# A change to a kernel

A Trainium2 kernel in raw Bass. Each change is traced through the code before it is run; then its result is given, and at the end why.

## The inputs

From the reference program:

~~~python
D_MODEL = 1024
BATCH = 1
SEQ = 512
DEPTH = 2
DEC_BATCH = 8
DEC_SEQ = 4
PAST_LEN = 4096
PAGE_SIZE = 128
N_MIXERS = 2
N_MLA_LAYERS = (DEPTH + 1) // 2
N_SWA_LAYERS = DEPTH // 2
RMS_EPS = 1e-6
ROPE_THETA = 10000.0
Q_BLOCK = 128
MLA_HEADS = 8
Q_LORA = 384
KV_LORA = 256
QK_NOPE = 128
QK_ROPE = 64
V_HEAD = 128
MLA_ROW = KV_LORA + QK_ROPE
MLA_SCALE = 1.0 / math.sqrt(QK_NOPE + QK_ROPE)
SWA_HEADS = 16
SWA_KV_HEADS = 4
SWA_GROUP = SWA_HEADS // SWA_KV_HEADS
SWA_HEAD_DIM = 64
WINDOW = 128
SWA_SCALE = 1.0 / math.sqrt(SWA_HEAD_DIM)
N_GROUPS = 4
EXPERTS_PER_GROUP = 8
N_EXPERTS = N_GROUPS * EXPERTS_PER_GROUP
TOP_K_IN_GROUP = 2
D_FF_EXPERT = 512
MOE_BLOCK = 128
kernel_name = 'hybrid_mla_swa_hmoe_step'
~~~

The reference program's inputs, by name, type and shape:

~~~text
x_prompt: float32 [1, 512, 1024]
x_sample: float32 [8, 4, 1024]
cache_mla: float32 [1, 320, 128, 320]
cache_swa_kv: float32 [1, 8, 128, 2, 4, 64]
page_table: int32 [8, 32]
norm_mix: float32 [2, 1024]
norm_ffn: float32 [2, 1024]
norm_final: float32 [1024]
mla_w_a: float32 [1, 1024, 704]
mla_q_norm: float32 [1, 384]
mla_wq_b: float32 [1, 384, 1536]
mla_kv_norm: float32 [1, 256]
mla_wkv_b: float32 [1, 256, 2048]
mla_wo: float32 [1, 1024, 1024]
swa_wqkv: float32 [1, 1024, 1536]
swa_bqkv: float32 [1, 1536]
swa_sinks: float32 [1, 16]
swa_wo: float32 [1, 1024, 1024]
swa_bo: float32 [1, 1024]
moe_w_group: float32 [2, 1024, 4]
moe_b_group: float32 [2, 4]
moe_w_expert: float32 [2, 1024, 32]
moe_b_expert: float32 [2, 32]
moe_w_gate: float32 [2, 32, 1024, 512]
moe_w_up: float32 [2, 32, 1024, 512]
moe_w_down: float32 [2, 32, 512, 1024]
~~~

## The kernel

This version passes the check below. Parts that the changes do not touch are left out, as marked.

~~~python
from contextlib import ExitStack
import concourse.bass as bass
from concourse import mybir
F32 = mybir.dt.float32
I32 = mybir.dt.int32
U32 = mybir.dt.uint32
ALU = mybir.AluOpType
ACT = mybir.ActivationFunctionType
X = mybir.AxisListType.X
XY = mybir.AxisListType.XY
P = 128
D = 1024
KD = D // P
SEQ, NB, NT = 512, 8, 4
NS = NB * NT
PT = SEQ // P
TILES = PT + 1
TOK = SEQ + NS
QL, CL, DR = 384, 256, 64
ROW = CL + DR
H, DN = 8, 128
# ... lines 22 to 27 stand in the diff
UNITS = H * PT
PIECES, BY_ACT, BY_DVE = 9, 4, 5
AT_STEP = ((0, 1), (2,), (3,), (4,), (5,), (6,), (7,), (8,))
SH, SKV, SD = 16, 4, 64
SG = SH // SKV
SUNITS = SH // 2
WIN = 128
SWA_SCALE = 1.0 / SD ** 0.5
QKV = (SH + 2 * SKV) * SD
NE, NG, EG = 32, 4, 8
FF = 512
KF = FF // P
BLK = 64
MORE = (TOK + BLK - 1) // BLK - 1
LIST = 2 * TOK // BLK + 1
FAR = 4096.0
EPS = 1e-6
NEG = -1e30
AHEAD = 2
LOOK = 3
FETCHES = NE
EARLY = 2
INTO = (EARLY, FETCHES // 2)
MADE = NE // 2 - EARLY
SAVES = ((TILES + 1) // 2, TILES // 2)
STORES = NE // 2 + 1
DMA = 16
SUMS_SWA = (TILES, TILES + 1)
ROOT_MOE = (0, 7)
ROOT_SWA = (5, 6)
ROOT_END = 12
SLOTS = 3
LOADS = tuple(sum((2 - e) % SLOTS == s for e in range(NE)) for s in range(SLOTS))
LOGITS = ((6, 7), (2, 4))
NORMED = (None, 0, None, TILES)
BACKS = (2, 2, 1)
OUT_MM = (("wo_mm", TILES + 1), ("wlong_mm", 23))
LAST_FIRST = (0, 1, 2, PT, PT - 1)
EVENTS = {
    "pool": "moe_done z_clear bo_added",
    "vector": """x_pad meansq h_ready hTb a_ms rows_ready cT_ready kv_dve qr_ready
        nm_ready o_m_ready wuk_dve qlat_ready nms_ready
        olat_ready oTs_ready wo_added lg_ready gsub_ready esub_ready sel_ready nb_ready
# ... lines 71 to 75 left out
    "tensor": """hT_mm a_mm rowsT_mm q_mm swap_mm s_mm pT_mm o_mm oT_mm wuk_mm qlat_mm
        qk_mm new_mm pv_mm oc_mm oTs_mm wo_mm lg_mm rank_mm pre_mm
        listrow_mm idx_mm gu_mm ht_mm d_mm xt_mm
        qrep_mm pT_s_mm pTn_mm""",
}
LATER = {
    "wlong_ev": ("nm_ready", UNITS),
    "qkr_ready": ("kv_dve", BY_DVE * PAIRS),
    "wk_ev": ("qr_ready", PAIRS),
    "wscore_ev": ("pT_m_ready", UNITS),
    "wp_norm": ("o_m_ready", UNITS),
    "kb_dve": ("olat_ready", 1),
    "zpT_dve": ("nms_ready", PARTS + 1),
    "wq_ev": ("q_act", BY_ACT * PAIRS),
    "wexp": ("p_ready", UNITS),
    "wpT_ev": ("oT_act", H),
    "woT_ev": ("kv_act", 0),
    "kb_act": ("wuk_act", 3),
    "zexp": ("p_s_ready", PARTS + 1),
    "wlong_mm": ("s_mm", UNITS),
    "wk_mm": ("q_mm", PIECES * PAIRS),
    "wq_mm": ("swap_mm", 0),
    "wscore_mm": ("pT_mm", UNITS),
    "wpT_mm": ("o_mm", UNITS),
    "wpv_mm": ("oT_mm", 0),
    "kb_mm": ("wuk_mm", 4),
    "z_mm": ("new_mm", 1),
    "sum_mm": ("s_mm", UNITS + 23),
    "page_mm": ("a_mm", TILES),
    "direct_ready": ("a_ms", TILES),
    "first_mm": ("rowsT_mm", TILES),
    "first_act": ("cqT_ready", TILES),
    "first_dve": ("cT_ready", TILES),
    "third_pages0": ("w_a_in", 1),
    "third_pages1": ("w_a_late_in", 1),
    "fourth_pages0": ("consts_in", 1),
    "fourth_pages1": ("mlaconst_in", 10),
}
# ... lines 114 to 120 stand in the diff
POOLS = TRANSFERS["pool"].split()
MORE_EVENTS = """more_marks more_idx_mm more_idx_cv more_xt_mm more_xeT more_gu_mm more_silu more_hid more_ht_mm
    more_hidT more_d_mm more_y0 more_y1 more_done"""
MORE_TRANSFERS = "more_weights more_gather0 more_gather1 more_scatter0 more_scatter1"
def slot_of(e):
    return (2 - e) % SLOTS
def cols(start, size):
    return slice(start, start + size) if isinstance(start, int) else bass.ds(start, size)
def rows_of(T):
    return NS if isinstance(T, int) and T == PT else P
class Arena:
    def __init__(self, mem, start, end):
        self.mem, self.at, self.end = mem, start, end
    def take(self, *shape, dt=F32):
        n = 1
        for size in shape:
            n *= size
        v = self.mem[:, self.at:self.at + n]
        self.at += n
        assert self.at <= self.end, (self.at, self.end)
        if dt is not F32:
            v = v.bitcast(dt)
        if len(shape) == 2:
            v = v.rearrange("p (a b) -> p a b", a=shape[0])
        elif len(shape) == 3:
            v = v.rearrange("p (a b c) -> p a b c", a=shape[0], b=shape[1])
        elif len(shape) == 4:
            v = v.rearrange("p (a b c d) -> p a b c d", a=shape[0], b=shape[1], c=shape[2])
        return v
def build(nc, a, o):
    with ExitStack() as ctx:
        WORDS = 53200
        mem = ctx.enter_context(nc.sbuf_tensor("mem", [P, WORDS], F32))
        ps = ctx.enter_context(nc.psum_tensor("ps", [P, 8, 512], F32))
        sig = {}
        for names in (*EVENTS.values(), *TRANSFERS.values()):
# ... lines 157 to 163 left out
        def happened(name, k):
            return k + AHEAD + (LATER[name][1] if name in LATER else 0)
        def landed(name, k):
            base, before = LATER.get(name, (name, 0))
            return (k + before if base in POOLS else k + before + AHEAD) * DMA
# ... lines 169 to 182 left out
        before = keep.take(P)
# ... lines 184 to 221 left out
        wo_m = over.take(KD, D)
# ... lines 223 to 225 left out
        m.at = max(m.at, work)
        oT = m.take(H, TOK)
# ... lines 228 to 234 left out
        causal = m.take(SEQ)
        ams = m.take(8)
        qnS = m.take(H, NS)
# ... lines 238 to 241 left out
        def pair_buffers():
            return m.take(SEQ), [m.take(SEQ) for _ in range(2)], [m.take(SEQ) for _ in range(2)], m.take(PT, 2 * DN)
# ... lines 244 to 251 left out
        p_m = [m.take(SEQ) for _ in range(2)]
# ... lines 253 to 259 left out
        wuk = x[:, 0:2 * H * DN].rearrange("p (k h n) -> p k h n", k=2, h=H)
        wukT = x[:, 2 * H * DN:4 * H * DN].rearrange("p (h k c) -> p h k c", h=H, k=2)
        o_s = [None, s.take(NB, CL)]
# ... lines 263 to 267 left out
        wuv = keysT[1][:, 0:2 * H * DN].rearrange("p (k h n) -> p k h n", k=2, h=H)
# ... lines 269 to 272 left out
        o_s[0] = s.take(NB, CL)
        mg, lg_s = (s.take(4, PARTS) for _ in range(2))
        s.at = rest + 2 * PAGES * ROW + 7 * TOK
        sel32 = s.take(NS)
# ... lines 277 to 279 left out
        m_s, other_s, nm_s, l_s, l2_s, w_s = (s.take(PARTS) for _ in range(6))
        dg = s.take(4, PARTS)
        over = Arena(mem, cq_at, cq_at + 2 * QL + CL + 2 * DR + QL)
        olatT = over.take(2, H, NS)
        pick = olatT.rearrange("p k h t -> p (k h t)").rearrange("p (j r) -> p j r", j=4)
# ... lines 285 to 306 left out
        r.at = moe_end - 96 - P
# ... lines 308 to 320 left out
        for at in te_from:
# ... lines 322 to 363 left out
        w.at = te_from[1]
# ... lines 365 to 373 left out
        def xt(T, n=P, c0=0, c1=D):
            return x[0:n, cols(T * D + c0, c1 - c0)]
# ... lines 376 to 385 left out
        def _(sp):
            start_counts(sp, "sync")
            sp.dma_start(xt(0), a["x_prompt"][0, 0:P, :]).then_inc(sig["x_first_in"], DMA)
            w_a_src = a["mla_w_a"][0].rearrange("(p k) n -> p k n", k=KD)
            sp.dma_start(w_a[:, 0:KD // 2], w_a_src[:, 0:KD // 2]).then_inc(sig["w_a_in"], DMA)
            sp.dma_start(w_a[:, KD // 2:], w_a_src[:, KD // 2:]).then_inc(sig["w_a_late_in"], DMA)
            sp.dma_start(x[:, D:PT * D].rearrange("p (t d) -> p t d", t=PT - 1),
                         a["x_prompt"][0, P:].rearrange("(t p) d -> p t d", p=P)).then_inc(sig["x_in"], DMA)
            sp.wait_ge(sig["x_pad"], happened("x_pad", 1))
            sp.dma_start(xt(PT, NS), a["x_sample"].rearrange("b t d -> (b t) d")).then_inc(sig["x_in"], DMA)
# ... lines 396 to 399 left out
            def rows_out(T):
                sp.wait_ge(sig["rows_ready"], happened("rows_ready", T + 1))
                n = rows_of(T)
                dst = (o["mla_rows_sample"][0].rearrange("b t c -> (b t) c") if n == NS
                       else o["mla_rows_prompt"][0, 0][cols(T * P, P), :])
                sp.dma_start(dst, rowbuf[0:n, :]).then_inc(sig["rows_out"], DMA)
            def load_pages(b):
                mine = [16 * i + j for i in range(2) for j in range(8)]
                at = [page for i in range(2) for page in page_numbers(mybir.EngineType.SP, b, mine[8 * i])]
                for n, j in enumerate(mine):
                    if n % 8 == 0:
                        sp.wait_ge(sig["page_mm"], happened("page_mm", 2 * (b - 2) + n // 8 + 1))
                    if n % 8 == 4:
                        sp.wait_ge(sig["pv_mm"], happened("pv_mm", 2 * (b - 2) + n // 8 + 1))
                    sp.dma_start(pages[b % 2][:, j, :], a["cache_mla"][0][bass.ds(at[n], 1)].rearrange("a p c -> p (a c)")
                                 ).then_inc(sig[f"pages{b % 2}" if n < 8 else f"third_pages{b % 2}"], DMA)
            def load_pair(j):
                sp.wait_ge(sig["q_mm"], happened("q_mm", PIECES * j - 2))
                for hh in range(2):
                    head = (2 * j + hh) * (DN + DR)
                    sp.dma_start(wqp[:, :, hh * DN:(hh + 1) * DN], wq[:, :, head:head + DN]).then_inc(sig["wqp_in"], DMA)
                    sp.dma_start(wqp[:, :, 2 * DN + hh * DR:2 * DN + (hh + 1) * DR], wq[:, :, head + DN:head + DN + DR]
                                 ).then_inc(sig["wqp_in"], DMA)
                sp.wait_ge(sig["q_mm"], happened("q_mm", PIECES * j))
                sp.dma_start(wkp, wkv[:, :, j * 4 * DN:(j + 1) * 4 * DN]).then_inc(sig["wkp_in"], DMA)
            load_pair(0)
            for L in range(2):
                sp.dma_start(gainT_ffn[:, L], a["norm_ffn"][L].rearrange("(p k) -> p k", k=KD)).then_inc(sig["rw_in"], DMA)
                sp.dma_start(rw[L][:, :, 0:NG], a["moe_w_group"][L].rearrange("(p k) n -> p k n", k=KD)
                             ).then_inc(sig["rw_in"], DMA)
                sp.dma_start(rw[L][:, :, NG:], a["moe_w_expert"][L].rearrange("(p k) n -> p k n", k=KD)
                             ).then_inc(sig["rw_in"], DMA)
            with sp.Fori(0, PT) as T:
                rows_out(T)
            rows_out(PT)
            wkv_heads = wkv.rearrange("p k (h c n) -> p k h c n", h=H, c=2)
            for j in range(1, PAIRS):
                if j == PAIRS - 1:
                    sp.wait_ge(sig["a_mm"], happened("a_mm", TILES))
                    sp.wait_ge(sig["sumsq_ready"], happened("sumsq_ready", TILES))
                    for k in range(2):
                        sp.dma_start(wuk[:, k], wkv_heads[:, k, :, 0, :]).then_inc(sig["wkvb_in"], DMA)
                load_pair(j)
# ... lines 443 to 450 stand in the diff
            for k in range(2):
                sp.dma_start(wuv[:, k], wkv_heads[:, k, :, 1, :]).then_inc(sig["wkvb_in"], DMA)
            def experts(L):
                start_more(sp, L, "weights")
                def gate_up(e, s):
                    for n, kind in enumerate(("gate", "up")):
                        sp.dma_start(wgt[s][n], a[f"moe_w_{kind}"][L][bass.ds(e, 1)].rearrange("a (p k) f -> p (a k f)", k=KD)
                                     ).then_inc(sig[f"gu{s}_in"], DMA)
                def down(e, s):
                    sp.dma_start(wgt[s][2], a["moe_w_down"][L][bass.ds(e, 1)].rearrange("a (p k) n -> p (a k n)", k=KF)
                                 ).then_inc(sig[f"d{s}_in"], DMA)
                def next_gate_up(e, s):
                    sp.wait_ge(sig["gu_mm"], happened("gu_mm", NE * L + e - 2))
                    gate_up(e, s)
                def next_down(e, s):
                    sp.wait_ge(sig["d_mm"], happened("d_mm", NE * L + e - 2))
                    down(e, s)
                if L:
                    sp.wait_ge(sig["wlong_mm"], happened("wlong_mm", 3 * PT + 1))
                else:
                    sp.wait_ge(sig["pv_mm"], happened("pv_mm", PARTS))
                    gate_up(1, 1)
                    sp.wait_ge(sig["oc_mm"], happened("oc_mm", 1))
                    down(1, 1)
                    sp.wait_ge(sig["oTs_mm"], happened("oTs_mm", 1))
                gate_up(0, 2)
                down(0, 2)
                if L:
                    sp.wait_ge(sig["state_out"], landed("state_out", 2))
                    sp.wait_ge(sig["wpv_mm"], happened("wpv_mm", PT * SUNITS))
                    gate_up(1, 1)
                    down(1, 1)
                sp.wait_ge(sig[OUT_MM[L][0]], happened(*OUT_MM[L]))
                sp.wait_ge(sig["root_ready"], happened("root_ready", ROOT_MOE[L] + TILES))
                gate_up(2, 0)
                for b in range(2):
# ... lines 487 to 514 left out
                for T in range(TILES):
                    if T >= 3:
                        sp.wait_ge(sig[f"ybuf{T % 3}"], landed(f"ybuf{T % 3}", BACKS[T % 3] * L + 1))
                    n = rows_of(T)
# ... lines 519 to 542 left out
            for T in range(TILES):
                sp.wait_ge(sig["y_ready"], happened("y_ready", T + 1))
                n = rows_of(T)
                dst = o["y_prompt"][0][T * P:(T + 1) * P, :] if T < PT else o["y_sample"].rearrange("b t d -> (b t) d")
                sp.dma_start(dst, h_fin[0:n, T, :]).then_inc(sig[f"y_out{T % 2}"], DMA)
            sp.wait_ge(sig["rows_out"], landed("rows_out", TILES))
# ... lines 549 to 552 left out
        def _(g):
# ... lines 554 to 559 left out
            g.wait_ge(sig["w_a_in"], landed("w_a_in", 1))
            for dst, src in ((qgain, row(a["mla_q_norm"][0])), (kvgain, row(a["mla_kv_norm"][0])),
                             (cos_tok, a["c_cos_tok"]), (sin_tok, a["c_sin_tok"]), (causal[:, SEQ - P:], a["c_causal"]), (swap, a["c_swap"]), (cosT, a["c_cosT"]), (sinT, a["c_sinT"])):
# ... lines 563 to 576 left out
            g.dma_start(sel32, a["c_sel32"]).then_inc(sig["mlaconst_in"], DMA)
            for b in range(2, NB):
                mine = [16 * i + 8 + j for i in range(2) for j in range(8)]
                at = [page for i in range(2) for page in page_numbers(mybir.EngineType.Pool, b, mine[8 * i])]
                for n, j in enumerate(mine):
                    if n % 8 == 0:
                        g.wait_ge(sig["page_mm"], happened("page_mm", 2 * (b - 2) + n // 8 + 1))
                    if n % 8 == 4:
                        g.wait_ge(sig["pv_mm"], happened("pv_mm", 2 * (b - 2) + n // 8 + 1))
                    g.dma_start(pages[b % 2][:, j, :], a["cache_mla"][0][bass.ds(at[n], 1)].rearrange("a p c -> p (a c)")
                                ).then_inc(sig[f"late_pages{b % 2}" if n < 8 else f"fourth_pages{b % 2}"], DMA)
            def experts(L):
# ... lines 589 to 600 left out
                if L == 0:
                    g.wait_ge(sig["pT_s_mm"], happened("pT_s_mm", PARTS))
                g.dma_start(gain, row(a["norm_ffn"][L])).then_inc(sig["gain_in"], DMA)
                for n_, T in enumerate(LAST_FIRST):
                    g.wait_ge(sig["h_ready"], happened("h_ready", NORMED[2 * L + 1] + n_ + 1))
                    n = rows_of(T)
# ... lines 607 to 680 left out
            for T in range(TILES):
                n = rows_of(T)
# ... lines 683 to 690 left out
        def _(act):
# ... lines 692 to 701 left out
            def square(L, T):
                act.wait_ge(sig["wo_added"], happened("wo_added", TILES * L + LAST_FIRST.index(T) + 1))
# ... lines 704 to 712 left out
            def turned(L, n_):
                n = rows_of(LAST_FIRST[n_])
# ... lines 715 to 724 left out
            def late_half(T):
                n = rows_of(T)
# ... lines 727 to 732 left out
            def squares(T):
                act.wait_ge(sig["x_in"] if T else sig["x_first_in"], landed("x_in", 2) if T else landed("x_first_in", 1))
                act.activation(v_m[0].rearrange("p t n -> p (t n)"), xt(T), ACT.Square, accum_out=sumsq[:, T:T + 1])
                act.drain().then_inc(sig["sumsq_ready"], 1)
            def latent(T):
                n = rows_of(T)
                A = 2 + 4 * (T % 2)
# ... lines 740 to 751 left out
            def latent_T(T):
                n = rows_of(T)
# ... lines 754 to 769 left out
            def piece(j, n):
# ... lines 771 to 773 left out
                if n == 0:
                    act.wait_ge(sig["qr_ready"], happened("qr_ready", j))
                    copy(qraw[:, 0:SEQ], ps[:, 6, :]).then_inc(sig["q_act"], 1)
# ... lines 777 to 794 left out
            def head_out(hh):
                act.wait_ge(sig["o_mm"], happened("o_mm", PT * (hh + 1)))
                copy(oT[:, hh, 0:SEQ], ps[:, 4 + hh % 2, :]).then_inc(sig["oT_act"], 1)
            def sample_queries(q):
# ... lines 799 to 802 left out
                if q == 2:
                    act.wait_ge(sig["qlat_mm"], happened("qlat_mm", 1))
                    copy(qlat[:, 1].rearrange("p b (h t) -> p b h t", h=H),
                         ps[:, 7, 0:H * NS].rearrange("p (h b t) -> p b h t", h=H, b=NB))
# ... lines 807 to 829 left out
            head_out(H - 1)
# ... lines 831 to 850 left out
            def weights_T(u):
                act.wait_ge(sig["pv_mm"], happened("pv_mm", max(u - 1, 0)))
# ... lines 853 to 861 left out
            def values(u):
                act.wait_ge(sig["pv_mm"], happened("pv_mm", u + 1))
                copy(o_s[u % 2][:, u // 2, :], ps[:, 7, 0:CL]).then_inc(sig["o_s_ready"], 1)
            weigh(0)
            for u in range(PARTS):
                weights_T(u)
                if u + 1 < PARTS:
                    weigh(u + 1)
                else:
                    act.wait_ge(sig["nms_ready"], happened("nms_ready", PARTS + 1))
# ... lines 872 to 945 left out
            def hidden(T):
                n = rows_of(T)
# ... lines 948 to 1043 left out
        def _(v):
# ... lines 1045 to 1047 left out
            v.memset(causal[:, 0:SEQ - P], 0.0)
# ... lines 1049 to 1058 left out
            def early_half(T):
                n = rows_of(T)
# ... lines 1061 to 1066 left out
            def latent(T):
                n = rows_of(T)
                A = 2 + 4 * (T % 2)
# ... lines 1070 to 1088 left out
                v.wait_ge(sig["rows_out"], landed("rows_out", T))
# ... lines 1090 to 1094 left out
                k1, k2 = ps[ch, A + 1, CL:CL + DR // 2], ps[ch, A + 1, CL + DR // 2:ROW]
                for dst, k, t in ((0, k1, c), (1, k2, s_), (2, k2, c), (3, k1, s_)):
# ... lines 1097 to 1101 left out
            def latent_T(T):
                n = rows_of(T)
# ... lines 1104 to 1126 left out
            def piece(j, n):
# ... lines 1128 to 1130 left out
                if n == 1:
                    v.tensor_copy(qnS[:, 2 * j:2 * j + 2, :], ps[:, 7, 0:2 * NS].rearrange("p (h t) -> p h t", h=2))
                    v.tensor_copy(qraw[:, SEQ:], ps[:, 7, 2 * NS:3 * NS])
                    v.drain().then_inc(sig["kv_dve"], 1)
                if n == 2:
                    v.tensor_tensor(qsw[:, 0:SEQ], ps[:, 6, :], sinT[:, 0:SEQ], ALU.mult)
                    v.tensor_tensor(qsw[:, SEQ:], ps[:, 7, P:P + NS], sinT[:, SEQ:], ALU.mult)
# ... lines 1138 to 1140 left out
                    v.tensor_tensor(qr[j % 2], qraw[:, 0:SEQ], qsw[:, 0:SEQ], ALU.add)
                    v.tensor_tensor(qrS[:, j, :], qraw[:, SEQ:], qsw[:, SEQ:], ALU.add)
# ... lines 1143 to 1149 left out
            def largest_m(u):
# ... lines 1151 to 1153 left out
                v.tensor_tensor_reduce(out=p_m[u % 2][:, 0:nk], in0=ps[:, u % 2, 0:nk], in1=causal[:, SEQ - nk:],
# ... lines 1155 to 1186 left out
            def sample_queries(q):
# ... lines 1188 to 1198 left out
                if q == 2:
                    v.wait_ge(sig["qlat_mm"], happened("qlat_mm", 1))
                    v.tensor_copy(qlat[:, 0].rearrange("p b (h t) -> p b h t", h=H),
                                  ps[:, 6, 0:H * NS].rearrange("p (h b t) -> p b h t", h=H, b=NB))
# ... lines 1203 to 1250 left out
            for u in range(PARTS):
                largest(u)
                if u + 2 < PARTS:
# ... lines 1254 to 1262 left out
            v.tensor_reduce(mt[0:NS], mg[0:NS].rearrange(by_half, c=2), XY, ALU.max)
            v.drain()
            over_groups = [mt[0:NS].unsqueeze(2).broadcast_to([NS, NB, 2]), lt_s[0:NS].unsqueeze(2).broadcast_to([NS, NB, 2])]
            for G in range(4):
                v.tensor_tensor(dg[0:NS, G].rearrange("p (b c) -> p b c", c=2), mg[0:NS, G].rearrange("p (b c) -> p b c", c=2),
                                over_groups[0], ALU.subtract)
            v.drain().then_inc(sig["nms_ready"], 1)
            v.wait_ge(sig["p_s_ready"], happened("p_s_ready", PARTS + 1))
            v.tensor_tensor(l_s, l_s, l2_s, ALU.add)
            v.drain()
            for G in range(4):
                v.tensor_scalar(lg_s[0:NS, G], l_s[G * NS:(G + 1) * NS, :], 0.5, None, ALU.mult)
            v.drain()
            late = lg_s[0:NS, 0].rearrange("p (b c) -> p b c", c=2)[:, :, 1]
            v.tensor_tensor(late, late, ln_s[0:NS], ALU.add)
            v.drain()
            v.tensor_tensor(lg_s[0:NS], lg_s[0:NS], dg[0:NS], ALU.mult)
            v.drain()
            v.tensor_reduce(lt_s[0:NS], lg_s[0:NS].rearrange(by_half, c=2), XY, ALU.add)
            v.drain()
            v.reciprocal(lt_s[0:NS], lt_s[0:NS])
            v.drain()
            for G in range(4):
                v.tensor_tensor(w_s[G * NS:(G + 1) * NS, :].rearrange("p (b c) -> p b c", c=2), dg[0:NS, G].rearrange("p (b c) -> p b c", c=2),
                                over_groups[1], ALU.mult)
            v.drain()
            v.wait_ge(sig["o_s_ready"], happened("o_s_ready", PARTS))
            by_half = w_s.rearrange("p (b c) -> p b c", c=2)
            for c in range(2):
                v.tensor_tensor(o_s[c], o_s[c], by_half[:, :, c:c + 1].broadcast_to([P, NB, CL]), ALU.mult)
            v.drain()
            v.tensor_tensor(o_s[0], o_s[0], o_s[1], ALU.add)
            v.drain().then_inc(sig["qlat_ready"], 1)
            def add_out(n_):
                T = LAST_FIRST[n_]
                n = rows_of(T)
                if n_ == 0:
# ... lines 1300 to 1309 stand in the diff
                        v.wait_ge(sig["wo_mm"], happened("wo_mm", n_ + 1 + c))
                    v.tensor_tensor(xt(T, n, c * FF, (c + 1) * FF), xt(T, n, c * FF, (c + 1) * FF), out[c], ALU.add)
                v.drain().then_inc(sig["wo_added"], 1)
            def turned(L, n_):
                n = rows_of(LAST_FIRST[n_])
                if L and n_ == 0:
                    v.wait_ge(sig["state_out"], landed("state_out", 2))
                    v.wait_ge(sig["windows_out"], landed("windows_out", 1 + 2 * NB))
                v.wait_ge(sig["hT_mm"], happened("hT_mm", TILES * (2 * L + 1) + n_ + 1))
                v.wait_ge(sig["lg_mm"], happened("lg_mm", TILES * L + n_ - 1))
                v.tensor_copy(hT_r[L][n_ % 2][:, 4:8, 0:n],
                              ps[:, 1, :].rearrange("p (k t) -> p k t", k=4)[:, :, 0:n]).then_inc(sig["hTb"], 1)
            def inverse(L, T):
                n_ = ROOT_MOE[L] + LAST_FIRST.index(T)
                v.wait_ge(sig["root_ready"], happened("root_ready", n_ + 1))
                v.reciprocal(rstd[:, T:T + 1], rstd[:, T:T + 1])
                v.drain()
            def logits(L, n_):
                T = LAST_FIRST[n_]
                n = rows_of(T)
                if n_ == 0:
                    for b in range(2):
                        v.wait_ge(sig[f"scattered{b}"], landed(f"scattered{b}", STORES * L + 1))
                v.wait_ge(sig["lg_mm"], happened("lg_mm", TILES * L + n_ + 1))
                v.scalar_tensor_tensor(out=lg[L][0:n, T, :], in0=ps[0:n, LOGITS[L][n_ % 2], 0:NG + NE],
                                       scalar=rstd[0:n, T:T + 1], in1=rbias[L][0:n], op0=ALU.mult, op1=ALU.add
                                       ).then_inc(sig["lg_ready"], 1)
            def normed(L, T):
                n = rows_of(T)
                v.scalar_tensor_tensor(out=h_r[L][T][0:n, :], in0=xt(T, n), scalar=rstd[0:n, T:T + 1], in1=gain[0:n, :],
                                       op0=ALU.mult, op1=ALU.mult).then_inc(sig["h_ready"], 1)
            add_out(0)
# ... lines 1342 to 1352 stand in the diff
            v.memset(lg[0], 0.0)
            v.wait_ge(sig["gain_in"], landed("gain_in", 2))
            for T in range(3):
                inverse(0, T)
                normed(0, T)
            add_out(3)
            logits(0, 0)
            turned(0, 1)
            inverse(0, PT)
            normed(0, PT)
            logits(0, 1)
            turned(0, 2)
            logits(0, 2)
            turned(0, 3)
            add_out(4)
            logits(0, 3)
            turned(0, 4)
            inverse(0, PT - 1)
            logits(0, 4)
            v.drain()
            def over_tiles(ap, n):
                return ap[:, 0:n].unsqueeze(1).broadcast_to([P, TILES, n])
            def over_last(ap, n):
                return ap.unsqueeze(2).broadcast_to([P, TILES, n])
            def first_largest(vals, n, top, low, hit, out):
                v.tensor_reduce(top, vals, X, ALU.max)
                v.drain()
                v.tensor_tensor(hit, vals, over_last(top, n), ALU.is_equal)
                v.drain()
                v.tensor_tensor(hit, hit, over_tiles(idxm, n), ALU.mult)
                v.drain()
                v.tensor_reduce(low, hit, X, ALU.min)
                v.drain()
                v.tensor_tensor(out, over_tiles(idxm, n), over_last(low, n), ALU.is_equal)
                v.drain()
            def experts(L):
                f = 2 * L + 1
# ... lines 1390 to 1571 left out
            def combine(L, T):
                n = rows_of(T)
# ... lines 1574 to 1580 left out
            def strip_in(T, c):
# ... lines 1582 to 1585 left out
                for dst, b0, c0, c1 in at:
                    v.scalar_tensor_tensor(out=dst, in0=ps[:, 6 + n % 2, c0:c1], scalar=rstd[:, T:T + 1],
                                           in1=bqkv[:, b0:b0 + c1 - c0], op0=ALU.mult, op1=ALU.add)
                v.drain().then_inc(sig["wlong_ev"], 1)
            def samples_in():
                v.wait_ge(sig["wlong_mm"], happened("wlong_mm", 3 * PT + 1))
                for c, dst, b0, c0, c1 in ((0, qkv[0:NS, 0:FF], 0, 0, FF), (1, qkv[0:NS, FF:2 * FF], FF, 0, FF),
                                           (2, qkv[0:NS, 2 * FF:QK], 2 * FF, 0, QK - 2 * FF), (2, vb[0:NS, PT, :], QK, QK - 2 * FF, FF)):
                    v.scalar_tensor_tensor(out=dst, in0=ps[c * NS:(c + 1) * NS, 6, c0:c1], scalar=rstd4[c * NS:(c + 1) * NS, :],
                                           in1=bqkv[c * NS:(c + 1) * NS, b0:b0 + c1 - c0], op0=ALU.mult, op1=ALU.add)
                v.drain().then_inc(sig["wlong_ev"], 1)
            def turn(T, out):
                n = rows_of(T)
# ... lines 1599 to 1616 left out
            def keys(T):
                n = rows_of(T)
# ... lines 1619 to 1624 left out
            def hidden(T):
                n = rows_of(T)
# ... lines 1627 to 1652 left out
            def add_out(T, n, c):
# ... lines 1654 to 1657 left out
                if c:
                    v.drain().then_inc(sig["wo_added"], 1)
# ... lines 1660 to 1801 left out
            v.drain().then_inc(sig["wo_added"], 1)
# ... lines 1803 to 1821 left out
            def final(T):
                n = rows_of(T)
# ... lines 1824 to 1842 left out
        def _(pe):
            start_counts(pe, "tensor")
            def mm(out, lhsT, rhs, start, stop):
                return pe.matmul(out, lhsT, rhs, start=start, stop=stop)
# ... lines 1847 to 1849 left out
            def turned_m(T):
                n = rows_of(T)
                pe.wait_ge(sig["x_in"] if T else sig["x_first_in"], landed("x_in", 2) if T else landed("x_first_in", 1))
# ... lines 1853 to 1858 left out
            def latent(T):
                n = rows_of(T)
                A = 2 + 4 * (T % 2)
                pe.wait_ge(sig["rows_ready"], happened("rows_ready", T - 1))
                for k in range(KD):
# ... lines 1864 to 1867 left out
                    if T == 0 and k == 0:
                        pe.wait_ge(sig["w_a_in"], landed("w_a_in", 1))
                    if T == 0 and k == KD // 2:
                        pe.wait_ge(sig["w_a_late_in"], landed("w_a_late_in", 1))
                    for part, c0, c1 in ((0, 0, QL), (1, QL, QL + ROW)):
                        at = part * n if T == PT else 0
                        last = mm(ps[at:at + n, A + part, 0:c1 - c0], hT_m[T % 2][:, k, 0:n], w_a[:, k, c0:c1], k == 0, k == KD - 1)
                last.then_inc(sig["a_mm"], 1)
            def latent_T(T):
                n = rows_of(T)
# ... lines 1878 to 1897 left out
            def piece(j, n):
                bank, par = 6 + n % 2, j % 2
                if n == 0:
                    pe.wait_ge(sig["wqp_in"], landed("wqp_in", 4 * (j + 1)))
                    pe.wait_ge(sig["kv_dve"], happened("kv_dve", BY_DVE * j))
                    for k in range(3):
                        last = mm(ps[:, 6, :], wqp[:, k, 2 * DN:3 * DN], cqT[:, k, 0:SEQ], k == 0, k == 2)
                if n == 1:
                    pe.wait_ge(sig["q_act"], happened("q_act", BY_ACT * j))
                    for part in range(3):
                        for k in range(3):
                            last = mm(ps[:, 7, part * NS:(part + 1) * NS], wqp[:, k, part * DN:(part + 1) * DN],
                                      cqT[:, k, SEQ:], k == 0, k == 2)
                if n == 2:
                    pe.wait_ge(sig["q_act"], happened("q_act", BY_ACT * j + 1))
                    pe.wait_ge(sig["kv_dve"], happened("kv_dve", BY_DVE * j + 1))
                    mm(ps[:, 6, :], swap, qraw[:, 0:SEQ], True, True)
                    last = mm(ps[:, 7, P:P + NS], swap, qraw[:, SEQ:], True, True)
                if n in (3, 4):
                    pe.wait_ge(sig["wkp_in"], landed("wkp_in", j + 1))
                    pe.wait_ge(sig["kv_dve"], happened("kv_dve", BY_DVE * j + 2))
                    for k in range(2):
                        last = mm(ps[:, 10 - n, :], wkp[:, k, 2 * (n - 3) * DN:(2 * (n - 3) + 1) * DN], cT[:, k, 0:SEQ], k == 0, k == 1)
                if n in (5, 6):
# ... lines 1922 to 1925 left out
                    for k in range(3):
                        last = mm(ps[:, 12 - n, :], wqp[:, k, (n - 5) * DN:(n - 4) * DN], cqT[:, k, 0:SEQ], k == 0, k == 2)
# ... lines 1928 to 1939 left out
            def scores_m(u):
                j, hh, qi = u // (2 * PT), u // PT % 2, u % PT
# ... lines 1942 to 1947 left out
                mm(ps[:, u % 2, 0:nk], qn[j % 2][hh][:, qi * P:nk], kn[j % 2][hh][:, 0:nk], True, False)
                mm(ps[:, u % 2, 0:nk], qr[j % 2][:, qi * P:nk], krT[hh][:, 0:nk], False, True).then_inc(sig["s_mm"], 1)
# ... lines 1950 to 1955 left out
            def values_m(u):
                j, hh, qi = u // (2 * PT), u // PT % 2, u % PT
# ... lines 1958 to 1963 left out
                for t in range(qi + 1):
                    last = mm(ps[:, 4 + hh, qi * P:(qi + 1) * P], v_m[j % 2][:, t, hh * DN:(hh + 1) * DN], pT_m[u % 2][:, t, :],
                              t == 0, t == qi)
                last.then_inc(sig["o_mm"], 1)
            def sample_queries(q):
                if q < 2:
                    if q == 0:
                        pe.wait_ge(sig["wkvb_in"], landed("wkvb_in", 2))
                        pe.wait_ge(sig["q_act"], happened("q_act", BY_ACT * PAIRS))
                        pe.wait_ge(sig["kv_dve"], happened("kv_dve", BY_DVE * PAIRS))
                    for n in range(2):
# ... lines 1975 to 1978 left out
                        for i in range(4):
                            hh, k = 4 * q + 2 * n + i // 2, i % 2
                            last = flip(ps[:, 6 + n, i * P:(i + 1) * P], wuk[:, k, hh, :])
                        last.then_inc(sig["wuk_mm"], 1)
                if q == 2:
                    pe.wait_ge(sig["wuk_act"], happened("wuk_act", 2))
                    pe.wait_ge(sig["wuk_dve"], happened("wuk_dve", 2))
                    for k in range(2):
                        for hh in range(H):
                            last = mm(ps[:, 6 + k, hh * NS:(hh + 1) * NS], wukT[:, hh, k, :], qnS[:, hh, :], True, True)
# ... lines 1989 to 2004 left out
                if q == 6:
                    pe.wait_ge(sig["qrep_act"], happened("qrep_act", 2))
                    for g in range(2):
                        for k in range(2):
                            mm(ps[:, 6, g * NS:(g + 1) * NS], qlat[:, k, 4 * g:4 * g + 4, :].rearrange("p b q -> p (b q)"),
                               cT[:, k, SEQ:], k == 0, False)
                        last = mm(ps[:, 6, g * NS:(g + 1) * NS], qmix[0:DR, 4 * g:4 * g + 4, :].rearrange("p b q -> p (b q)"),
                                  krT[0][0:DR, SEQ:], False, True)
# ... lines 2013 to 2029 left out
            def scores(u, j0, j1):
                b = u // 2
                if j0 == 0:
                    pe.wait_ge(sig["p_s_ready"], happened("p_s_ready", max(u - 1, 0)))
                    pe.wait_ge(sig["keysT_ready"], happened("keysT_ready", 2 * u + 2))
                for j in range(j0, j1):
                    for r in range(2):
                        rows = slice(64 * r, 64 * (r + 1))
                        for g in range(2):
                            block_ = keysT[u % 2][rows, g * QUARTER * ROW:(g + 1) * QUARTER * ROW].rearrange("p (n c) -> p n c", n=8)
                            last = mm(ps[64 * g:64 * (g + 1), 2 * (u % 2) + r, 0:2 * P].rearrange("p (n k) -> p n k", n=8),
                                      qpairs[j][rows, b, :], block_[:, :, 32 * j:32 * (j + 1)], j == 0, j == ROW // 32 - 1)
                if j1 == ROW // 32:
                    last.then_inc(sig["qk_mm"], 1)
            def weights_T(u):
                if u == 0:
                    pe.wait_ge(sig["oT_act"], happened("oT_act", H))
                pe.wait_ge(sig["p_s_ready"], happened("p_s_ready", u + 1))
                pe.wait_ge(sig["pT_s_ready"], happened("pT_s_ready", u))
                for n in range(8):
                    last = flip(ps[:, 4 + n // 4, n % 4 * P:(n % 4 + 1) * P], p_s[:, n * P:(n + 1) * P])
                last.then_inc(sig["pT_s_mm"], 1)
                if u % 2:
                    pe.wait_ge(sig["pTn_ready"], happened("pTn_ready", u // 2))
                    flip(ps[0:NS, 6, 0:NS], pn[0:NS, u // 2, :]).then_inc(sig["pTn_mm"], 1)
            def values(u):
                page = pages[u // 2 % 2][:, u % 2 * HALF:(u % 2 + 1) * HALF]
                pe.wait_ge(sig["o_s_ready"], happened("o_s_ready", u))
                pe.wait_ge(sig["pT_s_ready"], happened("pT_s_ready", u + 1))
                for i in range(4):
                    for G in range(4):
                        g, n = G // 2, 2 * i + G % 2
                        last = mm(ps[G * NS:(G + 1) * NS, 7, 0:CL], pT_s[u % 2][:, n, g, :],
                                  page[:, 8 * g + n, 0:CL], i == 0, i == 3 and (G > 0 or u % 2 == 0))
                    if i == 1:
                        last.then_inc(sig["page_mm"], 1)
                if u % 2:
# ... lines 2067 to 2093 stand in the diff
                pe.wait_ge(sig["wo_added"], happened("wo_added", TILES * L + n_ + 1))
                pe.wait_ge(sig["hTa"], happened("hTa", TILES * (2 * L + 1) + n_))
                pe.wait_ge(sig["hTb"], happened("hTb", TILES * (2 * L + 1) + n_))
                for k in range(KD):
                    last = flip(ps[:, k // 4, (k % 4) * P:(k % 4) * P + n], x[0:n, T * D + k:(T + 1) * D:KD])
                last.then_inc(sig["hT_mm"], 1)
            def logits(L, n_):
                n = rows_of(LAST_FIRST[n_])
                pe.wait_ge(sig["hTa"], happened("hTa", TILES * (2 * L + 1) + n_ + 1))
                pe.wait_ge(sig["hTb"], happened("hTb", TILES * (2 * L + 1) + n_ + 1))
                pe.wait_ge(sig["lg_ready"], happened("lg_ready", TILES * L + n_ - 1))
# ... lines 2105 to 2124 stand in the diff
            pe.wait_ge(sig["oTs_ready"], happened("oTs_ready", 1))
            turned(0, 0)
            project_out(3)
            logits(0, 0)
            turned(0, 1)
# ... lines 2130 to 2136 stand in the diff
            logits(0, 3)
            turned(0, 4)
            logits(0, 4)
            def keep_busy(n):
                for _ in range(n):
                    mm(ps[:, 7, :], ident, mem[:, TILES * D:TILES * D + FF], True, True)
            def experts(L):
                f = 2 * L + 1
                start_more(pe, L, "idx_mm xt_mm gu_mm ht_mm d_mm")
                pe.sem_inc(sig["more_d_mm"], 1)
                pe.wait_ge(sig["lg_ready"], happened("lg_ready", TILES * L + PT))
                keep_busy(8)
                pe.wait_ge(sig["sel_ready"], happened("sel_ready", L + 1))
                sel, direct = te_both[L][4], directs[L]
                mm(ps[:, 3, 0:TILES * NE], before, sel, True, False)
                for U in range(PT):
                    mm(ps[:, 3, (U + 1) * NE:TILES * NE], ones,
                       sel[:, U, :].unsqueeze(1).broadcast_to([P, PT - U, NE]), False, U == PT - 1)
                for T in range(TILES):
                    last = mm(ps[0:NE, 4, 0:1], sel[:, T, :], ones[:, 0:1], T == 0, T == TILES - 1)
                last.then_inc(sig["rank_mm"], 1)
                def numbers(q, b):
                    pe.wait_ge(sig["onehot_ready"], happened("onehot_ready", FETCHES * L + q + 1))
                    pe.wait_ge(sig["idx_ready"], happened("idx_ready", FETCHES * L + q))
                    turnstile(pe)
                    for T in range(TILES):
                        last = mm(ps[0:BLK, 4, 2 * b:2 * b + 2], onehot[b][:, T, :],
                                  code[:, :, T, cols(q, 1)].rearrange("p c a -> p (c a)"), T == 0, T == TILES - 1)
                    last.then_inc(sig["idx_mm"], 1)
                def rows_made(k):
                    pe.wait_ge(sig["direct_ready"], happened("direct_ready", MADE * L + k - EARLY + 1))
                    pe.wait_ge(sig["first_act"], happened("first_act", MADE * L + k - EARLY))
                    turnstile(pe)
                    pe.wait_ge(sig["first_dve"], happened("first_dve", MADE * L + k - EARLY))
                    for T in range(TILES):
                        for c in range(2):
                            last = mm(ps[c * BLK:(c + 1) * BLK, 7, :], marks[:, T, :], xt(T, P, c * FF, (c + 1) * FF),
# ... lines 2174 to 2318 left out
            def hidden(T):
# ... lines 2320 to 2325 left out
                n = rows_of(T)
# ... lines 2327 to 2341 left out
            def samples(k0, k1):
                if k0 == 0:
# ... lines 2344 to 2346 left out
                for k in range(k0, k1):
# ... lines 2348 to 2350 left out
                if k1 == KD:
                    last.then_inc(sig["wlong_mm"], 1)
            def keys(T):
                n = rows_of(T)
# ... lines 2355 to 2399 left out
            def out(T, n, c, k0, k1):
                if k0 == 0:
# ... lines 2402 to 2404 left out
                for k in range(k0, k1):
                    last = mm(ps[:, 6 + n % 2, :], oT_w[T % 2][:, k, :], wo_w[:, k, c * FF:(c + 1) * FF], k == 0, k == KD - 1)
                if k1 == KD:
# ... lines 2408 to 2427 left out
            for q in range(PT * SUNITS):
# ... lines 2429 to 2441 left out
                if T == 2:
# ... lines 2443 to 2452 left out
                    if u == 7:
# ... lines 2454 to 2456 left out
                        for b in range(NB):
                            for g in range(SKV):
# ... lines 2459 to 2461 left out
                                last = mm(ps[at, 7, b * NS:(b + 1) * NS], qS[rows, g // 2, b, :], kT_w[rows, g, SEQ:], True, True)
# ... lines 2463 to 2529 left out
_INS = ["x_prompt", "x_sample", "cache_mla", "cache_swa_kv", "page_table", "norm_mix", "norm_ffn", "norm_final",
        "mla_w_a", "mla_q_norm", "mla_wq_b", "mla_kv_norm", "mla_wkv_b", "mla_wo", "swa_wqkv", "swa_bqkv",
        "swa_sinks", "swa_wo", "swa_bo", "moe_w_group", "moe_b_group", "moe_w_expert", "moe_b_expert",
        "moe_w_gate", "moe_w_up", "moe_w_down"]
_OUTS = [("y_prompt", (1, SEQ, D)), ("y_sample", (NB, NT, D)), ("mla_rows_prompt", (1, 1, SEQ, ROW)),
         ("mla_rows_sample", (1, NB, NT, ROW)), ("swa_kv_prompt", (1, 1, WIN, 2, SKV, SD)),
         ("swa_kv_sample", (1, NB, WIN, 2, SKV, SD))]
def shape_constants(np):
# ... lines 2538 to 2540 left out
    pos = np.where(tok < SEQ, tok, 4096 + (tok - SEQ) % NT)
# ... lines 2542 to 2546 left out
        np.eye(P, dtype=f), (r[:, None] < r[None, :]).astype(f), np.ones((P, P), f), col(np.arange(BLK)),
        col(np.arange(NE)), col(np.arange(NE) - 1024), col(BLK * np.arange(1, MORE + 1)), r[:, None].astype(f),
        (tok - FAR).astype(f), (2 * tok - FAR).astype(f), (tok < TOK).astype(f)], axis=1)
    at = np.arange(TOK)
# ... lines 2551 to 2585 left out
~~~

## The check

Each version is built for the chip and then run in the instruction-level simulator with its race detector on. The run must end, and the outputs must be finite and agree with the reference within bounds. A version can fail by a data race, a semaphore race, a deadlock, NaN or inf, wrong values, a read of memory that it has not written, or a refusal by the build. The simulator fills memory that was never written with NaN and refuses most reads of bytes that still belong to an earlier tile.

## Change 1, to the kernel above

~~~diff
--- before.py
+++ after.py
@@ -22,6 +22,8 @@
 PAIRS = H // 2
 PAGES = 32
 HALF, QUARTER = PAGES // 2, PAGES // 4
+WO_FIRST = 5
+OUT_BANK = (0, 4, 2, 4, 2)
 PARTS = 2 * NB
 PHYS = 320
 MLA_SCALE = 1.0 / (DN + DR) ** 0.5
@@ -114,7 +116,7 @@
 TRANSFERS = {
     "pool": """gain_in consts_in xn_out0 xn_out1 gathered0 gathered1 scattered0 scattered1 late_pages0 late_pages1
         mlaconst_in swaconst_in""",
-    "sync": """x_first_in x_in w_a_in w_a_late_in wqp_in wkp_in pages0 pages1 wkvb_in wo_in rows_out gu0_in gu1_in gu2_in
+    "sync": """x_first_in x_in w_a_in w_a_late_in wqp_in wkp_in pages0 pages1 wkvb_in wo_in wo_late_in rows_out gu0_in gu1_in gu2_in
         d0_in d1_in d2_in wqkv_in wo_w_in y_out0 y_out1 state_out windows_out cacheb_in ptab_in rw_in
         ybuf0 ybuf1 ybuf2""",
 }
@@ -443,8 +445,11 @@
             sp.wait_ge(sig["ptab_in"], landed("ptab_in", 1))
             for b in range(2, NB):
                 load_pages(b)
+            wo = a["mla_wo"][0].rearrange("(k p) n -> p k n", p=P)
+            sp.wait_ge(sig["pv_mm"], happened("pv_mm", PARTS - 3))
+            sp.dma_start(wo_m[:, 0:WO_FIRST], wo[:, 0:WO_FIRST]).then_inc(sig["wo_in"], DMA)
             sp.wait_ge(sig["pv_mm"], happened("pv_mm", PARTS - 2))
-            sp.dma_start(wo_m, a["mla_wo"][0].rearrange("(k p) n -> p k n", p=P)).then_inc(sig["wo_in"], DMA)
+            sp.dma_start(wo_m[:, WO_FIRST:], wo[:, WO_FIRST:]).then_inc(sig["wo_late_in"], DMA)
             sp.wait_ge(sig["qk_mm"], happened("qk_mm", PARTS))
             sp.dma_start(x[:, 0:PT * D].rearrange("p (t d) -> p t d", t=PT),
                          a["x_prompt"][0].rearrange("(t p) d -> p t d", p=P)).then_inc(sig["x_in"], DMA)
@@ -1300,10 +1305,10 @@
                     v.wait_ge(sig["x_in"], landed("x_in", 3))
                 if n_ < PT:
                     v.wait_ge(sig["wo_mm"], happened("wo_mm", n_ + 1))
-                out = [ps[0:n, 2 + 2 * (n_ % 2) + c, :] for c in range(2)]
+                out = [ps[0:n, OUT_BANK[n_] + c, :] for c in range(2)]
                 if n == NS:
                     out[1] = keysT[0][0:n, 0:FF]
-                    v.tensor_copy(out[1], ps[n:2 * n, 2 + 2 * (n_ % 2) + 1, :])
+                    v.tensor_copy(out[1], ps[n:2 * n, OUT_BANK[n_] + 1, :])
                     v.drain()
                 for c in range(2):
                     if n_ == PT:
@@ -1342,11 +1347,11 @@
             v.wait_ge(sig["oc_mm"], happened("oc_mm", 1))
             for k in range(2):
                 v.tensor_copy(olatT[:, k].rearrange("p h (b t) -> p b h t", b=NB),
-                              ps[:, 0, k * NB * NS:(k + 1) * NB * NS].rearrange("p (b h t) -> p b h t", b=NB, h=H))
+                              ps[:, 6, k * NB * NS:(k + 1) * NB * NS].rearrange("p (b h t) -> p b h t", b=NB, h=H))
             v.drain().then_inc(sig["olat_ready"], 1)
             add_out(1)
             v.wait_ge(sig["oTs_mm"], happened("oTs_mm", 1))
-            v.tensor_copy(oT[:, :, SEQ:], ps[:, 1, 0:H * NS].rearrange("p (h t) -> p h t", h=H)
+            v.tensor_copy(oT[:, :, SEQ:], ps[:, 6, 0:H * NS].rearrange("p (h t) -> p h t", h=H)
                           ).then_inc(sig["oTs_ready"], 1)
             add_out(2)
             turned(0, 0)
@@ -2067,27 +2072,33 @@
                     pe.wait_ge(sig["pTn_ready"], happened("pTn_ready", u // 2 + 1))
                     last = mm(ps[0:NS, 7, 0:CL], pTn[0:NS, :], rowbuf[0:NS, 0:CL], False, True)
                 last.then_inc(sig["pv_mm"], 1)
+            def project_out(n_, c0=0, c1=2, k0=0, k1=H, whole=True):
+                T = LAST_FIRST[n_]
+                n = rows_of(T)
+                pe.wait_ge(sig["wo_added"], happened("wo_added", n_ - 1))
+                for c, k in ([(c, k) for k in range(H) for c in range(2)] if n == NS else
+                             [(c, k) for c in range(c0, c1) for k in range(k0, k1)]):
+                    at = c * NS if n == NS else 0
+                    last = mm(ps[at:at + n, OUT_BANK[n_] + c, :], oT[:, k, T * P:T * P + n], wo_m[:, k, c * FF:(c + 1) * FF],
+                              k == 0, k == H - 1)
+                if whole:
+                    last.then_inc(sig["wo_mm"], 1)
             scores(0, 0, 8)
             pe.wait_ge(sig["qrep_act"], happened("qrep_act", 3))
             scores(0, 8, ROW // 32)
             for u in range(PARTS):
                 if u + 1 < PARTS:
                     scores(u + 1, 0, ROW // 64)
+                else:
+                    pe.wait_ge(sig["wo_in"], landed("wo_in", 1))
+                    project_out(0, 0, 1, 0, 4, whole=False)
                 weights_T(u)
                 if u + 1 < PARTS:
                     scores(u + 1, ROW // 64, ROW // 32)
+                else:
+                    project_out(0, 0, 1, 4, WO_FIRST, whole=False)
+                    project_out(0, 1, 2, 0, 2, whole=False)
                 values(u)
-            def project_out(n_, c0=0, c1=2, k0=0, k1=H):
-                T = LAST_FIRST[n_]
-                n = rows_of(T)
-                pe.wait_ge(sig["wo_added"], happened("wo_added", n_ - 1))
-                for c, k in ([(c, k) for k in range(H) for c in range(2)] if n == NS else
-                             [(c, k) for c in range(c0, c1) for k in range(k0, k1)]):
-                    at = c * NS if n == NS else 0
-                    last = mm(ps[at:at + n, 2 + 2 * (n_ % 2) + c, :], oT[:, k, T * P:T * P + n], wo_m[:, k, c * FF:(c + 1) * FF],
-                              k == 0, k == H - 1)
-                if k1 == H:
-                    last.then_inc(sig["wo_mm"], 1)
             def turned(L, n_):
                 T = LAST_FIRST[n_]
                 n = rows_of(T)
@@ -2105,20 +2116,22 @@
                 for k in range(KD):
                     last = mm(ps[0:n, LOGITS[L][n_ % 2], 0:NG + NE], hT_r[L][n_ % 2][:, k, 0:n], rw[L][:, k, :], k == 0, k == KD - 1)
                 last.then_inc(sig["lg_mm"], 1)
-            pe.wait_ge(sig["wo_in"], landed("wo_in", 1))
-            project_out(0)
+            pe.wait_ge(sig["wo_late_in"], landed("wo_late_in", 1))
+            project_out(0, 0, 1, WO_FIRST, H, whole=False)
+            project_out(0, 1, 2, 2, H)
+            project_out(1, 0, 1, whole=False)
             pe.wait_ge(sig["o_s_ready"], happened("o_s_ready", PARTS))
             pe.wait_ge(sig["qlat_ready"], happened("qlat_ready", 2))
             for b in range(NB):
                 for k in range(2):
-                    last = mm(ps[:, 0, (k * NB + b) * NS:(k * NB + b + 1) * NS], o_s[0][:, b, k * P:(k + 1) * P], sel32, True, True)
+                    last = mm(ps[:, 6, (k * NB + b) * NS:(k * NB + b + 1) * NS], o_s[0][:, b, k * P:(k + 1) * P], sel32, True, True)
             last.then_inc(sig["oc_mm"], 1)
-            project_out(1)
+            project_out(1, 1, 2)
             pe.wait_ge(sig["olat_ready"], happened("olat_ready", 1))
             pe.wait_ge(sig["wkvb_in"], landed("wkvb_in", 4))
             for hh in range(H):
                 for k in range(2):
-                    last = mm(ps[:, 1, hh * NS:(hh + 1) * NS], wuv[:, k, hh, :], olatT[:, k, hh, :],
+                    last = mm(ps[:, 6, hh * NS:(hh + 1) * NS], wuv[:, k, hh, :], olatT[:, k, hh, :],
                               k == 0, k == 1)
             last.then_inc(sig["oTs_mm"], 1)
             project_out(2)
@@ -2130,7 +2143,7 @@
             project_out(4, 0, 1)
             logits(0, 1)
             turned(0, 2)
-            project_out(4, 1, 2, 0, 4)
+            project_out(4, 1, 2, 0, 4, whole=False)
             logits(0, 2)
             turned(0, 3)
             project_out(4, 1, 2, 4)
~~~

### Trace

1. The diff, in order.
 - Constants `WO_FIRST = 5` and `OUT_BANK = (0, 4, 2, 4, 2)`.
 - A new DMA semaphore, `wo_late_in`, in the sync list.
 - SP: the `wo_m` load splits into k 0..4 after `pv_mm` 13 and k 5..7 after `pv_mm` 14.
 - DVE `add_out`: its PSUM bank comes from `OUT_BANK`.
 - DVE olat and oTs copies: bank 0 and bank 1 both become bank 6.
 - PE: `project_out` moves up, takes its bank from `OUT_BANK`, and increments by `whole`. Parts of tile 0 run inside trip u=15.
 - PE after the loop: waits `wo_late_in`, finishes tile 0, does half of tile 1, then oc into bank 6, the rest of tile 1, and oTs into bank 6.
 - PE `project_out(4, 1, 2, 0, 4, whole=False)`.

2. Semaphore `wo_late_in`. It stands in `TRANSFERS["sync"]`, and `start_counts(sp, "sync")` is given that list by name; its body is left out. It is not in `POOLS`, so `landed("wo_late_in", 1)` = (1+2)*16 = 48, the same form as `wo_in`. One DMA increments each of the two names, and one PE wait reads each. The printed names come to under the 256 on the core, of which some are reserved. No wait can be met by a different DMA's increments.

3. SP order. The last wait in `load_pages(7)` is `happened("pv_mm", 2*5+1+1)`, that is 12. Then come 13, 14, and `qk_mm` 16. Each is reached by PE before PE asks for `wo_in`: `values(12)` gives `pv_mm` 13, long before u=15. `wo_late_in` needs `values(13)`, also earlier. PE asks for `wo_in` after `scores(15)` has been issued in trip 14, so `qk_mm` is not held up either. No cycle.

4. Does the earlier DMA overwrite pages still being read? Trips map as b=u//2: u=12 and 13 use `pages[0]`, u=14 and 15 use `pages[1]`. `values(u)` reads `pages[...][:, u%2*HALF:(u%2+1)*HALF]`, so u=12 reads pages 0..15, which is 16*320 = 5120 words; u=13 reads words 5120..10239. The first load writes 5*1024 = 5120 words after u=12, the second 3072 words after u=13. If `wo_m` starts where `pages[0]` starts, the split is exact to the word. The lines placing `over` and `pages` are left out; the old single wait on `pv_mm` 14 agrees with that placement. The other use of a half is the keysT transposition, which must precede `scores(12)`, and that waits `keysT_ready` 2*12+2. `values(12)` follows on PE, where matmuls complete in program order. The printed lines show no later access to those 5120 words.

5. Which k are read under which wait? In u=15 after `wo_in`: c0 k 0..3, then c0 k 4, then c1 k 0..1. All are below 5. After `wo_late_in`: c0 k 5..7, c1 k 2..7. Together both halves cover k 0..7 once each. `start` is true only at k==0, `stop` only at k==7.

6. Can the split accumulation be disturbed? c0 stays open in bank 0 while `weights_T(15)` writes banks 4, 5 and 6, and both c0 and c1, in bank 1, while `values(15)` writes bank 7. The Trainium skill's PSUM page confines a first matmul's clearing of written-bits to the bank and quadrants that it writes. No other group enters banks 0 or 1 before `turned(0, 0)`. The sums survive.

7. Are banks 0 and 1 free at u=15? `scores(u)` writes 2*(u%2)+r: u=14 uses 0 and 1, u=15 uses 2 and 3. The readers of u=14's scores are DVE's maximum and ACT's exponential. `weights_T(14)`, in the preceding trip, waits `p_s_ready` 15, so the exponential of u=14 is finished, and the maximum feeds it. This is the same strength that `scores(u)` demands through `p_s_ready` u-1 before reusing a bank pair. No bank conflict arises from what is printed.

8. Is `oT` ready for T=0? `oT[:, k, 0:128]` for all eight heads is written by ACT's `head_out`; `weights_T(0)` waits `oT_act` 8, fifteen trips before. Sample columns 512.. are not read by tile 0. `wo_added` with n_-1 = -1 gives threshold 1 against a starting lead of 2, so it passes.

9. Tile 1 in banks 4 and 5, its first half issued before the wait on `o_s_ready`. Those banks last held the u=15 transposed weights; `values(15)` waits `pT_s_ready` 16 first. PE then writes bank 4. Covered, although the first half now precedes `qlat_ready`.

10. oc into bank 6. Its last contents are the `pTn` transpose at u=15, `ps[0:NS, 6, 0:NS]`. `values(15)` waits `pTn_ready` 15//2+1 = 8, so the copy is done. oc fills columns (k*8+b)*32 up to 512, one whole bank, each matmul start and stop on disjoint columns. DVE reads `ps[:, 6, k*256:(k+1)*256]`, the matching bank, after `oc_mm`.

11. oTs into the same bank 6. PE waits `olat_ready` 1, which DVE raises from a drain after both copies out of bank 6. So there is no overlap between the read of oc and the write of oTs. hh*32 up to 256 columns; each hh pair opens and closes before the next, on disjoint columns. DVE reads bank 6 after `oTs_mm` and raises `oTs_ready`.

12. Next user of bank 6: `logits(0, 0)`, with `LOGITS[0] = (6, 7)`. Before it PE has `pe.wait_ge(sig["oTs_ready"], happened("oTs_ready", 1))`, printed just ahead of `turned(0, 0)`. So the new bank does not collide with logits; that wait closes it.

13. Next user of banks 0 and 1: `turned(0, 0)`, which waits `wo_added` 1, the drained end of `add_out(0)`. Banks 2 and 3: tile 2 writes after `p_s_ready` 16 from `weights_T(15)` freed u=15's scores; tile 4 waits `wo_added` 3, so `add_out(2)` is done. Banks 4 and 5: tile index 3 waits `wo_added` 2, so `add_out(1)` is done. Its NS layout puts c=1 at rows 32..63 of bank 5, and DVE copies `ps[n:2*n, OUT_BANK[3]+1]`, the same place.

14. Counting `wo_mm`. Tile 0 gives 1 (only the k 2..7 call is whole), tile 1 gives 1, tile 2 gives 1, index 3 gives 1, tile 4 gives 1 for c=0 and 1 for its last call. Six in all, and `OUT_MM` expects `TILES + 1` = 6. Each increment sits on the last matmul of its tile. `add_out(1)` waits 2, which comes only after c=1 of tile 1.

15. Engine cycle? DVE runs add_out(0), oc copy, add_out(1), oTs copy, add_out(2). PE supplies `wo_mm` 1, `oc_mm`, `wo_mm` 2, `oTs_mm`, `wo_mm` 3 in that order; its third tile asks `wo_added` 1. Nothing waits backwards.

16. Weighing. Banks, counts and the k coverage agree. The riskiest access is the early DMA into words 0..5119 of `wo_m`, closed by the wait on `pv_mm` `PARTS - 3` if the unseen placement is the start of `pages[0]`. The next riskiest is tile 0 in banks 0 and 1, closed by `p_s_ready` 15 in `weights_T(14)`. The forecast is a pass, with the residual doubt on that placement.

Verdict before the run: it passes the check (chance of passing: 88 in 100).

### Result

The version passed the check. It also gave the right result on a Trainium2 chip.

## Why change 1 passed

A near version failed with a semaphore race:

~~~text
SemaphoreRace: PE (I-8294) waits for semaphore $213 wo_in >= 48, which can be met by SP (I-855) (incremented it to 48) and also by SP (I-857) (incremented it to 64): on hardware the wait may pass after either.
~~~

From that version to this one:

~~~diff
--- before.py
+++ after.py
@@ -117,5 +117,5 @@
     "pool": """gain_in consts_in xn_out0 xn_out1 gathered0 gathered1 scattered0 scattered1 late_pages0 late_pages1
         mlaconst_in swaconst_in""",
-    "sync": """x_first_in x_in w_a_in w_a_late_in wqp_in wkp_in pages0 pages1 wkvb_in wo_in rows_out gu0_in gu1_in gu2_in
+    "sync": """x_first_in x_in w_a_in w_a_late_in wqp_in wkp_in pages0 pages1 wkvb_in wo_in wo_late_in rows_out gu0_in gu1_in gu2_in
         d0_in d1_in d2_in wqkv_in wo_w_in y_out0 y_out1 state_out windows_out cacheb_in ptab_in rw_in
         ybuf0 ybuf1 ybuf2""",
@@ -450,5 +450,5 @@
             sp.dma_start(wo_m[:, 0:WO_FIRST], wo[:, 0:WO_FIRST]).then_inc(sig["wo_in"], DMA)
             sp.wait_ge(sig["pv_mm"], happened("pv_mm", PARTS - 2))
-            sp.dma_start(wo_m[:, WO_FIRST:], wo[:, WO_FIRST:]).then_inc(sig["wo_in"], DMA)
+            sp.dma_start(wo_m[:, WO_FIRST:], wo[:, WO_FIRST:]).then_inc(sig["wo_late_in"], DMA)
             sp.wait_ge(sig["qk_mm"], happened("qk_mm", PARTS))
             sp.dma_start(x[:, 0:PT * D].rearrange("p (t d) -> p t d", t=PT),
@@ -2117,5 +2117,5 @@
                     last = mm(ps[0:n, LOGITS[L][n_ % 2], 0:NG + NE], hT_r[L][n_ % 2][:, k, 0:n], rw[L][:, k, :], k == 0, k == KD - 1)
                 last.then_inc(sig["lg_mm"], 1)
-            pe.wait_ge(sig["wo_in"], landed("wo_in", 2))
+            pe.wait_ge(sig["wo_late_in"], landed("wo_late_in", 1))
             project_out(0, 0, 1, WO_FIRST, H, whole=False)
             project_out(0, 1, 2, 2, H)
~~~

The place easiest to break is the split load of `wo_m`. Two SP transfers fill it, and PE uses k 0 to 4 before k 5 to 7 need to have landed.

In the near version both increment `wo_in`. The count stands at 32, I-855 takes it to 48 and I-857 to 64. SP issues the second after `pv_mm` 14, which `values(13)` gives, while PE asks for `wo_in` only in trip u=15. Nothing holds the second transfer behind PE's wait or behind the first transfer's increments, so the message reports that `wo_in >= 48` "can be met by" either.

The rule is in the message and in the Trainium skill's DMA page: engines of one transfer finish independently, so two transfers in flight on one semaphore can fill the count before the first has landed. PE could then multiply by `wo_m` columns still holding old bytes.

Here `.then_inc(sig["wo_late_in"], DMA)` gives the second transfer its own count, and `pe.wait_ge(sig["wo_late_in"], landed("wo_late_in", 1))` guards k 5 to 7. Each wait now has one transfer behind it.

The bank moves hold by printed waits: `p_s_ready` 15 before banks 0 and 1, `pTn_ready` 8 before oc enters bank 6, `olat_ready` before bank 6 is reused, `oTs_ready` before `logits(0, 0)`.

The trace in hindsight. The forecast was right. Step 2 decided it: one transfer per name, one wait per name, threshold 48.

Step 14 is false in "Each increment sits on the last matmul of its tile": `project_out(4, 0, 1)` also increments, on the last matmul of tile 4's first half. The total of six stands, and DVE's `n_ + 1 + c` waits 5 and 6 for it.

Step 4 rested on the left-out placement of `over` and `pages` and on the left-out transposition; step 7 on the left-out DVE maximum; step 8 on the body of `start_counts`. The result shows no race there in the simulator and a right result on the chip run, but not the exact placement.

To carry over. When one DMA load is split so that a consumer can start on the first part, check that each part in flight has its own semaphore, unless the second issue is ordered after the wait for the first or after the first's completion increments.
